# A change to a kernel

A Trainium2 kernel in raw Bass for eight cores. Each change is traced through the code before it is run; then its result is given, and at the end why.

## The inputs

From the reference program:

~~~python
D_MODEL = 1024
BATCH = 4
SEQ = 4096
DEPTH = 1
N_META = 16
CONV_WIDTH = D_MODEL
CONV_KERNEL = 31
POOL_WIDTH = D_MODEL
POOL_WINDOWS = (2, 4, 8, 16)
N_POOL_GROUPS = len(POOL_WINDOWS)
POOL_GROUP_DIM = POOL_WIDTH // N_POOL_GROUPS
N_BRANCHES = 2
D_FF = int(math.ceil(8 * D_MODEL / 3 / 256) * 256)
D_IN = 2 * CONV_WIDTH + POOL_WIDTH + N_BRANCHES * D_MODEL
RMS_EPS = 1e-6
LN_EPS = 1e-5
kernel_name = "hybrid_conv_pool_gated_encoder_block"
def setup_inputs(seed: int = 0) -> dict:
    key = jax.random.key(seed)
    ks = jax.random.split(key, 24)
    f32 = jnp.float32
    L, D = DEPTH, D_MODEL
    def nrm(k, shape, fan_in):
        return jax.random.normal(k, shape, f32) * (fan_in ** -0.5)
    def gain(k, shape):
        return 1.0 + 0.05 * jax.random.normal(k, shape, f32)
    return {
        "x": jax.random.normal(ks[0], (BATCH, SEQ, D), f32),
        "meta_tokens": jax.random.normal(ks[1], (N_META, D), f32),
        "g_mix": gain(ks[2], (L, D)),
        "w_in": nrm(ks[3], (L, D, D_IN), D),
        "b_gate": 0.02 * jax.random.normal(ks[4], (L, N_BRANCHES * D), f32),
        "w_dw": nrm(ks[5], (L, CONV_KERNEL, CONV_WIDTH), CONV_KERNEL),
        "b_dw": 0.02 * jax.random.normal(ks[6], (L, CONV_WIDTH), f32),
        "ln_g": gain(ks[7], (L, CONV_WIDTH)),
        "ln_b": 0.02 * jax.random.normal(ks[8], (L, CONV_WIDTH), f32),
        "w_conv_out": nrm(ks[9], (L, CONV_WIDTH, D), CONV_WIDTH),
        "w_pool": nrm(ks[10], (L, N_POOL_GROUPS, POOL_GROUP_DIM, POOL_GROUP_DIM), POOL_GROUP_DIM),
        "pool_scale": gain(ks[11], (L, POOL_WIDTH)),
        "w_pool_out": nrm(ks[12], (L, POOL_WIDTH, D), POOL_WIDTH),
        "w_o": nrm(ks[13], (L, D, D), D),
        "g_ffn": gain(ks[14], (L, D)),
        "w_ffn_gate": nrm(ks[15], (L, D, D_FF), D),
        "w_ffn_up": nrm(ks[16], (L, D, D_FF), D),
        "w_ffn_down": nrm(ks[17], (L, D_FF, D), D_FF),
        "g_final": gain(ks[18], (D,)),
    }
~~~

## The kernel

This version passes the check below. Parts that the changes do not touch are left out, as marked.

~~~python
import collections
import numpy as np
import concourse.bass as bass
import concourse.mybir as mybir
from concourse.bass_utils import run_bass_kernel_spmd
F32 = mybir.dt.float32
BF16 = mybir.dt.bfloat16
ALU = mybir.AluOpType
AF = mybir.ActivationFunctionType
D = 1024
KC = 8
SEQ = 4096
BATCH = 4
NMETA = 16
DFF = 2816
NFC = DFF // 128
NCORES = 8
TOK = 2048
TT = 512
NB = TOK // TT
HALO = 15
NPC = 5
PW = 416
EXT = NPC * PW
HE = EXT // 2
HP = PW // 2
NG = 16
KW = 31
WINS = (2, 4, 8, 16)
RMS_EPS = 1e-6
LN_EPS = 1e-5
NSLOT = 9
NZT = 21
PIECES = ((0, 256), (256, 256), (512, 256), (768, 416), (1184, 448), (1632, 448))
NX = len(PIECES)
RW = TOK // 2 + 12
RWP = 1040
HALVES = ((0, 1024), (1024, 1024))
S_W = 1040
FD_PARTS = ((0, 0, TT), (1, 0, TT), (2, 0, TT), (3, 0, 256), (3, 256, 256))
(PC_BGA, PC_BGB, PC_PSC, PC_GMIX, PC_GFFN, PC_GFIN) = range(0, 48, 8)
PC_BDW, PC_LNG, PC_LNB = 48, 64, 80
PC_COLS = 96
START = """q00 q01 q03 q02 a00 a01 a02 a03 S0 q11 n00 q10 n01 a10 q12 q13 a11 a12 t00 a13 t02 S1 t01 q23 n10 t03
# ... lines 45 to 48 left out
REACH = {0: (HALO // 2 - 1, PIECES[0][1]), NX - 1: (0, HALO + TOK + 7 - PIECES[-1][0])}
def window_steps(c):
    return max(1, WINS[c // 2].bit_length() - 1 + (WINS[c // 2] > 2))
def rix(g):
    return g % 2 + (4 if g // 2 == KC - 1 else 2 * (g // 2 % 2))
class Plan:
# ... lines 55 to 68 left out
    def put(self, *name):
        self.order.append(name)
    def pump(self, n):
        for _ in range(n):
            if self.bg:
                self.step(self.bg.popleft())
# ... lines 75 to 106 left out
    def load(self, n=1):
        for _ in range(n):
            if self.nld < len(self.weights):
                self.put("ld", self.nld)
                self.nld += 1
    def release(self, *names):
        for n in names:
            self.freed.append(n)
            self.load()
# ... lines 116 to 150 left out
    def windows_done(self, c):
        while ("w", c, 1, window_steps(c) - 1) in self.bg:
            self.step(self.bg.popleft())
    def vg(self, c):
        for p in range(NPC):
            self.put("vg", c, p)
            if p == 2:
                self.put("ao", c, 0)
            self.pump(1)
        self.put("ao", c, 1)
        self.release(f"gate{c}", f"val{c}")
    def conv(self, c):
        self.windows_done(c)
        for g in (2 * c, 2 * c + 1):
            for h in range(2):
                self.put("cv", g, h)
            self.put("acc", g)
            self.pump(1)
            if g + 4 < NG:
                self.put("cw", g + 4)
    def ztile(self, key):
        i, by = self.zfree.popleft()
        self.z[key] = i
        self.zfrom[key] = by
        return i
# ... lines 176 to 188 left out
        self.ztile("po3")
# ... lines 190 to 249 left out
    def gate(self, n, c, b):
        self.ztile((n, c, b))
        self.put(n, c, b)
    def pooled(self, c, b):
        while not self.zfree:
            self.pump(1)
        self.gate("B", c, b)
        self.put("P", c, b)
        self.pump(1)
    def merge(self, c, b):
        self.put("C", c, b)
        for n in "AB":
            self.zfree.append((self.z[n, c, b], ("C", c, b)))
    def fold(self, g):
        for ki in range(2):
            for h in range(2):
                self.put("fold", g, ki, h)
        if g == 1:
            self.zfree.append((self.z["po3"], ("fold", 1, 1, 1)))
            self.release("wpl1", "po2")
        else:
            self.release(f"wpl{g}", f"po{2 * g}", f"po{2 * g + 1}")
        self.pump(2)
    def stage_ffn(self):
# ... lines 274 to 301 left out
                self.put("wfd", j - 2)
        for b in range(3):
            self.put("h2", b)
        for n in range(len(FD_PARTS)):
            for c in range(KC):
                self.put("fd", n, c)
                if c == 1 and n > 0:
                    self.put("sp", n - 1)
                if c == (4 if n == 4 else 3) and n > 0:
                    self.put("on", n - 1)
                    if n == 1:
                        self.put("h2", 3)
        self.put("sp", 4)
        self.put("on", 4)
    def tiles_of(self, name):
        k = name[0]
        if k == "t":
            return [(name, [f"pool{name[2]}"])]
        if k == "vg":
            return [(("gt",) + name[1:], [f"gate{name[1]}"]), (("vl",) + name[1:], [f"val{name[1]}"])]
        if k in "AB":
            return [(name, [f"g{k}{name[1]}"])]
        if k == "C":
            return [(name, [f"co{name[1]}"])]
        if k == "fold":
            g = name[1]
            return [(name, [f"wpl{g}", f"po{2 * g}", f"po{2 * g + 1}"])]
        if k == "lnst":
            return [(("lm", name[1]), []), (("lq", name[1]), [])]
        if k == "wo":
            return [(name, [f"wo{name[2]}"])]
        if k == "gu":
            return [(("fg",) + name[1:], [f"fg{name[1]}"]), (("fu",) + name[1:], [f"fu{name[1]}"])]
        if k in ("S", "cv", "P", "rs", "fd", "sp"):
            return [(name, [])]
        return []
    def count(self):
        self.nth = {}
        kinds = collections.Counter()
        self.tile, self.bank, self.before, self.final = {}, {}, {}, {}
        had = {}
        ring = 0
        for name in self.order:
            kinds[name[0]] += 1
            self.nth[name] = kinds[name[0]]
            for key, weights in self.tiles_of(name):
                self.tile[key] = len(self.tile) + 1
                for w in weights:
                    self.final[w] = self.tile[key]
                if key[0] in ("S", "rs", "sp") or key in (("lm", 0), ("lq", 0)):
                    continue
                self.bank[key] = ring % 6
                self.before[key] = had.get(ring % 6)
                had[ring % 6] = key
                ring += 1
        self.slot, self.loads = {}, {}
        used = collections.Counter()
        where = list(range(NSLOT)) + [None] * len(self.weights)
        for n, w in enumerate(self.weights):
            s = n if n < NSLOT else self.slot[self.freed[n - NSLOT]]
            used[s] += 1
            self.slot[w] = s
            self.loads[w] = 16 * used[s]
class Queue:
    def __init__(self, engine):
        self.engine = engine
        self.passed = {}
    def wait_ge(self, sem, value):
        if value > self.passed.get(id(sem), 0):
            self.passed[id(sem)] = value
            self.engine.wait_ge(sem, value)
def build_nc():
    nc = bass.Bass("TRN2", target_bir_lowering=False)
    plan = Plan()
    nth, tile, z = plan.nth, plan.tile, plan.z
    def din(name, shape, dt=F32):
        return nc.dram_tensor(name, list(shape), dt, kind="ExternalInput")
# ... lines 379 to 389 left out
    ic_d = din("invc", [128, 32])
    cw_d = din("cw", [NG, 128, 512])
    pm_d = din("pmask", [128, 128])
    out_d = nc.dram_tensor("out", [NB, 128, KC * TT], F32, kind="ExternalOutput")
    r_d = nc.dram_tensor("rd", [2 * NB, TT], F32, kind="Internal")
    h1_d = nc.dram_tensor("h1d", [NB, 128, KC * TT], F32, kind="Internal")
    a_d = nc.dram_tensor("ad", [KC, 128, 2, HE], BF16, kind="Internal")
    top = nc.sbuf_top
    cur = [(nc.sbuf_base + 63) // 64 * 64]
    def at(name, shape, dt, off):
        t = nc.alloc_sbuf_tensor_at(name, list(shape), dt, offset=off)
        assert off + int(np.prod(shape[1:])) * mybir.dt.size(dt) <= top, (name, off, top)
        return t
    def reserve(nbytes):
        off = cur[0]
        cur[0] += (nbytes + 63) // 64 * 64
        assert cur[0] <= top, (cur[0], top)
        return off
    def alloc(name, shape, dt):
        return at(name, shape, dt, reserve(int(np.prod(shape[1:])) * mybir.dt.size(dt)))
    pc = alloc("pc_s", [128, PC_COLS], F32)
    ones = alloc("ones_s", [128, 128], F32)
    invc = alloc("invc_s", [128, 32], F32)
# ... lines 413 to 417 left out
    oB = reserve(KC * EXT * 4)
# ... lines 419 to 421 left out
    oZ = reserve(NZT * 2048)
# ... lines 423 to 435 left out
    pmask = at("pmask_s", [128, 128], F32, oW + 8192)
# ... lines 437 to 448 left out
    po3 = at("po3t", [128, 1024], BF16, oZ + z["po3"] * 2048)
    h1b = [at(f"h1b{i}", [128, KC, TT], F32, o) for i, o in enumerate((oM, oM + 16384, oZ + 16384, oW))]
    sq1 = [at(f"sq1_{i}", [128, TT], F32, oZ + i * 2048) for i in range(3)]
    ac1 = [at(f"ac1_{i}", [128, TT], F32, oZ + 6144 + i * 2048) for i in range(2)]
    sgf = [at(f"sgf{i}", [128, TT], F32, oZ + 10240 + i * 2048) for i in range(3)]
    vT = at("vT", [128, KC, TOK], BF16, oA)
    foff = [oM + i * 4096 for i in range(8)] + [oW + i * 4096 for i in range(4)] + \
           [oB + i * 4096 for i in range(10)]
    fT = [at(f"fT{j}", [128, TOK], BF16, foff[j]) for j in range(NFC)]
    FDB = NFC * 128 * 2
    fdoff = [oB + 40960 + i * FDB for i in range(4)] + [oZ + 16384 + i * FDB for i in range(4)]
    rq = [at(f"rq{i}", [128, 128], F32, oZ + 38912 + i * 512) for i in range(2)]
    rb = at("rb", [128, TT], F32, oZ + 38912 + 1024)
    wfd = [at(f"wfd{c}", [128, NFC, 128], BF16, fdoff[c]) for c in range(KC)]
    h2b = [at(f"h2b{i}", [128, KC, TT], F32, o) for i, o in enumerate((oA, oA + 16384, oS))]
    ps = [nc.alloc_psum_tensor(f"ps{i}", [128, 512], F32) for i in range(8)]
    sem = nc.alloc_semaphore
    d_x = [sem(f"d_x{i}") for i in range(NX)]
    d_pc, d_invc, d_pmask, d_po3, d_out = (sem(f"d_{n}") for n in ("pc", "invc", "pmask", "po3", "out"))
    d_slot = [sem(f"d_slot{i}") for i in range(NSLOT)]
    d_cw = [sem(f"d_cw{i}") for i in range(4)]
    d_ad = [sem(f"d_ad{i}") for i in range(4)]
# ... lines 471 to 473 left out
    d_h1 = [sem(f"d_h1{b}") for b in range(NB)]
    d_fd = [sem(f"d_fd{c}") for c in range(KC)]
    d_h2 = [sem(f"d_h2{i}") for i in range(3)]
    d_r = [sem("d_rstore"), sem("d_rload")]
    t_done = sem("t_done")
    a_sqx, a_rstd, a_psb, a_sg, a_conv, a_tanh, a_ln, a_silu, a_weff, a_sqh, a_rsh, a_gate, a_sqo, a_rso, a_take = (
        sem(f"a_{n}") for n in ("sqx", "rstd", "psb", "sg", "conv", "tanh", "ln", "silu", "weff", "sqh", "rsh", "gate",
                                "sqo", "rso", "take"))
    v_const, v_sqx, v_u, v_hb, v_win, v_a, v_acc, v_ln, v_weff, v_pool, v_merge, v_h1, v_v, v_f, v_h2, v_sumo, v_out = (
        sem(f"v_{n}") for n in ("const", "sqx", "u", "hb", "win", "a", "acc", "ln", "weff", "pool", "merge", "h1", "v",
                                "f", "h2", "sumo", "out"))
    g_sub, g_wps, g_sumh = (sem(f"g_{n}") for n in ("sub", "wps", "sumh"))
    e_rms, e_ln = eps[:, 0:1], eps[:, 1:2]
    def pcc(col, c):
        return pc[:, col + c:col + c + 1]
    def par(ap):
        return ap.rearrange("p (e x) -> p e x", e=2)
    def alt(ap):
        return ap.rearrange("p (x e) -> p e x", e=2)
    def w(name, k):
        return (po3 if name == "po3" else slot[plan.slot[name]])[:, k * 128:(k + 1) * 128]
    def wps(g, km):
        return slot[plan.slot[f"wpl{g}"]][:, km * 512:km * 512 + 256]
    def bank(key):
        if key in (("lm", 0), ("lq", 0)):
            return ps[6 if key[0] == "lm" else 7]
        return ps[plan.bank[key]]
    def normed(p, i):
        return 4 * nth["n", p, i // 4] - 3 + i % 4
    def full(p):
        return 4 * max(nth["n", p, 0], nth["n", p, 1])
    def adds_x(p, i):
        return nth["a", p, i] + sum(1 for q in (("q", 0, 2), ("q", 0, 3)) if plan.order.index(q) < plan.order.index(("a", p, i)))
    def squares_x(p, h):
        return nth["q", p, h] - sum(1 for q in (("q", 0, 2), ("q", 0, 3)) if plan.order.index(q) < plan.order.index(("q", p, h)))
    def reach(p):
        lo, hi = REACH.get(p, (0, PIECES[p][1]))
        return lo, hi, hi - lo
    W_AT = {}
# ... lines 513 to 516 left out
    def windows(c):
        return W_AT["w", c, 1, window_steps(c) - 1]
    def ln_at(h, g):
        n = 4
        for t in plan.order:
            if t[0] == "ln":
                n += (2 if t == ("ln", 1, 0) else 0) + (1 if t[2] in far(t[1]) else 2)
                if t == ("ln", h, g):
                    return n
    def far(h):
        return [g for g in range(NG) if (g % 3 if h else g % 2)]
    LN_ALL = max(ln_at(1, g) for g in range(NG))
    def sumh(b, c):
        return 7 * b + c
    def sumo(n, c):
        return 7 * n + c
    def acc_at(g, h, s):
        return 2 * g - 1 + s if g < NG - 2 else 2 * (NG - 3) + 4 * (g - NG + 2) + 2 * h + s + 1
    ACC_ALL = acc_at(NG - 1, 1, 1)
# ... lines 536 to 560 left out
            return v_f, nth[("gu",) + key[1:]]
        if k == "fd":
            return v_h2, nth[key]
    TANH = {}
    for t in plan.order:
        if t[0] in "AB":
            TANH[t] = len(TANH) + 1
    def z_free(key):
        by = plan.zfrom[key]
        if by is None:
            return v_acc, ACC_ALL
        if by[0] == "C":
            return v_merge, 2 * nth[by]
        if by[0] == "ln":
            return v_ln, ln_at(1, NG - 1) if by[1] else ln_at(0, NG - 1)
        if by[0] == "lncopy":
            return v_ln, ln_at(0, NG - 1) + 2
        return t_done, tile[by]
    def u_cols(b):
        x0 = (HALO + b % 2) // 2 + (b // 2) * TT
        return lambda k: uT[:, k, 1 - b % 2, x0:x0 + TT]
    def tensor(e):
        q = Queue(e)
        def empty(key):
            if plan.before[key] is not None:
                s, v = freed(plan.before[key])
                q.wait_ge(s, v)
        def loaded(name):
            if name == "po3":
                q.wait_ge(d_po3, 16)
            else:
                q.wait_ge(d_slot[plan.slot[name]], plan.loads[name])
        def chain(out, pairs):
            for i, (lhsT, rhs) in enumerate(pairs):
                m = e.matmul(out, lhsT=lhsT, rhs=rhs, start=i == 0, stop=i == len(pairs) - 1)
            m.then_inc(t_done, 1)
        def chain_of(out, pair):
            for i in range(KC):
                lhsT, rhs = pair(i)
                m = e.matmul(out, lhsT=lhsT, rhs=rhs, start=i == 0, stop=i == KC - 1)
            m.then_inc(t_done, 1)
        for t in plan.order:
# ... lines 603 to 616 left out
                def pair(i):
                    q.wait_ge(v_u, normed(p, i))
                    return w(f"pool{c}", i), uT[:, i, :, (o + lo) // 2:(o + hi) // 2]
# ... lines 620 to 649 left out
                def pair(i):
                    q.wait_ge(a_weff if c < 4 else v_weff, i + 1)
                    return weff[:, i, c * 128:(c + 1) * 128], mT[:, i, b % 2, (b // 2) * TT:(b // 2 + 1) * TT]
# ... lines 653 to 657 left out
                def pair(i):
                    q.wait_ge(d_rg[b // 2][i], 32)
                    return w(f"co{c}", i), actT[i][b]
# ... lines 661 to 683 left out
                def pair(i):
                    q.wait_ge(v_merge, 2 * nth["C", i, b])
                    return w(f"wo{c}", i), mrg[i][b]
# ... lines 687 to 693 left out
            elif k == "gu":
                _, j, b = t
                tok = slice(b * TT, (b + 1) * TT)
                for key, name in ((("fg", j, b), f"fg{j}"), (("fu", j, b), f"fu{j}")):
                    loaded(name)
                    empty(key)
                    def pair(i):
                        q.wait_ge(v_v, KC * b + i + 1)
                        return w(name, i), vT[:, i, tok]
                    chain_of(bank(key)[:], pair)
            elif k == "fd":
                _, n, c = t
                b, o, m = FD_PARTS[n]
                q.wait_ge(d_fd[c], 16)
                q.wait_ge(v_f, nth["gu", NFC - 1, b])
                empty(t)
                chain(bank(t)[:, 0:m], [(wfd[c][:, j, :], fT[j][:, b * TT + o:b * TT + o + m]) for j in range(NFC)])
            elif k == "sp":
                n = t[1]
                m = FD_PARTS[n][2]
                if n < 4:
                    q.wait_ge(v_sumo, sumo(n, 7))
                    q.wait_ge(a_rso, max(2 * n - 1, 0))
                    for j in range(4):
                        i = e.matmul(ps[6][32 * j:32 * j + 32, 0:m // 4], lhsT=ones[:, 0:32],
                                     rhs=ac1[n % 2][:, j * m // 4:(j + 1) * m // 4], start=True, stop=True,
                                     tile_position=(0, 32 * j))
                    i.then_inc(t_done, 1)
                else:
                    q.wait_ge(a_rso, 2 * n - 1)
                    q.wait_ge(v_sumo, sumo(n, 6))
                    e.matmul(ps[6][:, 0:m], lhsT=ones[:], rhs=ac1[n % 2][:, 0:m], start=True, stop=False)
                    q.wait_ge(a_sqo, KC * len(FD_PARTS))
                    e.matmul(ps[6][:, 0:m], lhsT=ones[:], rhs=sq1[(KC - 1) % 3][:, 0:m], start=False,
                             stop=True).then_inc(t_done, 1)
    def scalar(e):
        q = Queue(e)
        def act(out, in_, func, bias=None, scale=1.0):
            if bias is None:
                return e.activation(out=out, in_=in_, func=func, scale=scale)
            return e.activation(out=out, in_=in_, func=func, scale=scale, bias=bias)
        q.wait_ge(v_const, 3)
        act(warm[:], e_rms, AF.Ln, bias=e_rms)
        for t in plan.order:
            k = t[0]
            if k == "q":
                _, p, h = t
                if p > 0 or h < 2:
                    o, n = PIECES[p]
                    q.wait_ge(d_x[p], 16)
                    act(sqx[:, 2 * h:2 * h + 2, o:o + n], xb[p][:, 2 * h:2 * h + 2, :], AF.Square).then_inc(a_sqx, 1)
            elif k == "S":
                p = t[1]
# ... lines 747 to 813 left out
                        q.wait_ge(t_done, tile["rs", b - 2])
# ... lines 815 to 831 left out
            elif k == "gu":
# ... lines 833 to 835 left out
                if nth[t] > 3:
                    q.wait_ge(v_f, nth[t] - 3)
                act(sgf[(nth[t] - 1) % 3][:], bank(key)[:], AF.Silu).then_inc(a_gate, 1)
            elif k == "fd":
                _, n, c = t
                b, o, m = FD_PARTS[n]
                q.wait_ge(v_h2, nth[t])
                if c == 0:
                    if n > 1:
                        q.wait_ge(t_done, tile["sp", n - 2])
                    out = ac1[n % 2]
                else:
                    if c > 3:
                        q.wait_ge(v_sumo, sumo(n, c - 3))
                    elif n > 0:
                        q.wait_ge(v_sumo, sumo(n - 1, {1: 7, 2: 5, 3: 6}[c]))
                    out = sq1[c % 3]
                act(out[:, 0:m], h2b[b % 3][:, c, o:o + m], AF.Square).then_inc(a_sqo, 1)
            elif k == "sp":
                n = t[1]
                m = FD_PARTS[n][2]
                q.wait_ge(t_done, tile[t])
                if n < 4:
                    if n > 0:
                        q.wait_ge(d_r[0], 16 * n)
                    act(rq[0][:, 0:m // 4], ps[6][:, 0:m // 4], AF.Ln, bias=e_rms).then_inc(a_rso, 1)
                    q.wait_ge(a_rso, 2 * n + 1)
                    act(rq[1][:, 0:m // 4], rq[0][:, 0:m // 4], AF.Exp, scale=-0.5).then_inc(a_rso, 1)
                else:
                    q.wait_ge(v_sumo, sumo(n, 6))
                    act(sq1[0][:, 0:m], ps[6][:, 0:m], AF.Ln, bias=e_rms).then_inc(a_rso, 1)
                    q.wait_ge(a_rso, 2 * n + 1)
                    q.wait_ge(v_out, KC * n)
                    act(ps[7][:, 0:m], sq1[0][:, 0:m], AF.Exp, scale=-0.5).then_inc(a_take, 1)
            elif k == "on":
                n = t[1]
                if n < 4:
                    m = FD_PARTS[n][2]
                    q.wait_ge(d_r[1], 16 * (n + 1))
                    if n > 0:
                        q.wait_ge(v_out, KC * n)
                    act(ps[7][:, 0:m], rb[:, 0:m], AF.Copy).then_inc(a_take, 1)
    def vector(e):
        q = Queue(e)
        def tt(out, a, b, op):
            return e.tensor_tensor(out=out, in0=a, in1=b, op=op)
        def stt(out, a, s, b, op0, op1):
            return e.scalar_tensor_tensor(out=out, in0=a, scalar=s, in1=b, op0=op0, op1=op1)
        e.memset(ones[:], 1.0 / D).then_inc(v_const, 1)
        e.memset(eps[:, 0:1], RMS_EPS).then_inc(v_const, 1)
        e.memset(eps[:, 1:2], LN_EPS).then_inc(v_const, 1)
        done = collections.Counter()
        used = [0, 0]
        def window(c, half, s):
# ... lines 890 to 895 left out
            own = alt(psb[c][:, HALO + t0:HALO + t0 + n])
            q.wait_ge(a_psb, nth["t", NX - 1 if half else 3, c])
            if wd == 2:
                tt(m, alt(psb[c][:, lo:lo + n]), own, ALU.subtract).then_inc(v_win, 1)
                done["win"] += 1
                return
# ... lines 902 to 922 left out
        for t in plan.order:
# ... lines 924 to 1038 left out
            elif k == "vn":
                _, b, c = t
                q.wait_ge(a_rsh, 2 * (b + 1))
                q.wait_ge(v_h1, nth["wo", b, c])
                stt(vT[:, c, b * TT:(b + 1) * TT], h1b[b][:, c, :], pcc(PC_GFFN, c), ps[7][:], ALU.mult,
                    ALU.mult).then_inc(v_v, 1)
            elif k == "gu":
                _, j, b = t
                key = ("fu", j, b)
                q.wait_ge(t_done, tile[key])
                q.wait_ge(a_gate, nth[t])
                if j < 12:
                    q.wait_ge(d_h1[(0, 1, 3)[j // 4]], 16)
                tt(fT[j][:, b * TT:(b + 1) * TT], bank(key)[:], sgf[(nth[t] - 1) % 3][:], ALU.mult).then_inc(v_f, 1)
            elif k == "fd":
                _, n, c = t
                b, o, m = FD_PARTS[n]
                x = h2b[b % 3][:, c, o:o + m]
                q.wait_ge(t_done, tile[t])
                q.wait_ge(d_h2[b % 3], 16 * (b // 3 + 1))
                tt(x, bank(t)[:, 0:m], x, ALU.add).then_inc(v_h2, 1)
                if c > 0 and (n, c) != (4, KC - 1):
                    a = ac1[n % 2][:, 0:m]
                    q.wait_ge(a_sqo, nth[t])
                    q.wait_ge(v_sumo, sumo(n, c - 1))
                    tt(a, a, sq1[c % 3][:, 0:m], ALU.add).then_inc(v_sumo, 1)
            elif k == "on":
                n = t[1]
                b, o, m = FD_PARTS[n]
                q.wait_ge(a_take, n + 1)
                q.wait_ge(v_h2, KC * (n + 1))
                for c in range(KC):
                    x = h2b[b % 3][:, c, o:o + m]
                    stt(x, x, pcc(PC_GFIN, c), ps[7][:, 0:m], ALU.mult, ALU.mult).then_inc(v_out, 1)
    def gpsimd(e):
        q = Queue(e)
        source = {}
        for c in range(KC):
# ... lines 1077 to 1083 left out
        for t in plan.order:
            k = t[0]
            if k == "x":
                p = t[1]
                if p:
                    o, n = PIECES[p]
                    e.dma_start(out=xb[p][:].rearrange("p k t -> p (k t)"),
                                in_=xp_d.ap()[:, KC * o:KC * (o + n)]).then_inc(d_x[p], 16)
            elif k == "ld":
                name = plan.weights[t[1]]
# ... lines 1094 to 1110 left out
                    q.wait_ge(t_done, tile["cv", g - 4, 1])
# ... lines 1112 to 1124 left out
            elif k == "sub":
                _, h, g = t
                d = d_sb[g][:, h * TT:(h + 1) * TT]
                q.wait_ge(v_ln, 1 if h == 0 else 2)
                e.tensor_tensor(out=d, in0=d, in1=zt[z["mean", h]][:], op=ALU.subtract).then_inc(g_sub, 1)
            elif k == "xr":
                b = t[1]
                if b == 0:
                    q.wait_ge(t_done, tile["P", 7, 3])
                    e.dma_start(out=h1b[0][:].rearrange("p k t -> p (k t)"), in_=xr_d.ap()[0]).then_inc(d_xr[0], 16)
            elif k == "wo":
                _, b, c = t
                if c > 0:
                    a = ac1[b % 2][:]
                    q.wait_ge(a_sqh, nth[t])
                    q.wait_ge(g_sumh, sumh(b, c - 1))
                    e.tensor_tensor(out=a, in0=a, in1=sq1[c % 3][:], op=ALU.add).then_inc(g_sumh, 1)
            elif k == "wfd":
                c = t[1]
                q.wait_ge(t_done, tile["wo", NB - 1, KC - 1])
                if c > 3:
                    q.wait_ge(d_h1[2], 16)
                e.dma_start(out=wfd[c][:].rearrange("p j m -> p (j m)"), in_=w_fd.ap()[c]).then_inc(d_fd[c], 16)
    def sync(e):
        q = Queue(e)
        e.dma_start(out=xb[0][:].rearrange("p k t -> p (k t)"), in_=xp_d.ap()[:, 0:KC * PIECES[0][1]]).then_inc(d_x[0], 16)
        e.dma_start(out=pc[:], in_=pc_d.ap()).then_inc(d_pc, 16)
        e.dma_start(out=invc[:], in_=ic_d.ap()).then_inc(d_invc, 16)
        for t in plan.order:
            k = t[0]
            if k == "setup":
                q.wait_ge(v_u, KC * NX)
                e.dma_start(out=pmask[:], in_=pm_d.ap()).then_inc(d_pmask, 16)
            elif k == "im":
                c = t[1]
                for h in range(2):
                    q.wait_ge(d_ad[2 * (c % 2) + h], 16 * (c // 2 + 1))
                if c == 1:
                    q.wait_ge(v_win, max(windows(6), windows(7)))
                elif c == KC - 1:
                    q.wait_ge(v_win, max(W_AT.values()))
                    for h in range(2):
                        q.wait_ge(d_ad[h], 16 * 4)
                for g in (2 * c, 2 * c + 1):
                    if 1 < c < KC - 1:
                        q.wait_ge(t_done, tile["cv", g - 4, 1])
# ... lines 1171 to 1175 left out
            elif k == "si":
                _, h, c = t
                q.wait_ge(a_silu, 2 * nth[t])
                for g in (2 * c, 2 * c + 1):
                    r0 = 64 * (g % 2)
                    e.dma_start(out=cell[c][r0:r0 + 64, :, h, 1, :], in_=actX[g][h]).then_inc(d_rg[h][c], 16)
            elif k == "xr":
# ... lines 1183 to 1185 left out
                if b:
                    q.wait_ge(t_done, tile["P", 7, 3])
                    if b == 2:
                        q.wait_ge(v_merge, 2 * nth["C", 7, 3])
                    e.dma_start(out=h1b[b][:].rearrange("p k t -> p (k t)"), in_=xr_d.ap()[b]).then_inc(d_xr[b], 16)
            elif k == "vn":
                _, b, c = t
                if c == KC - 1:
                    q.wait_ge(v_v, KC * (b + 1))
                    e.dma_start(out=h1_d.ap()[b], in_=h1b[b][:].rearrange("p k t -> p (k t)")).then_inc(d_h1[b], 16)
            elif k == "h2":
                b = t[1]
                q.wait_ge(d_h1[b], 16)
                q.wait_ge(t_done, tile["fu", NFC - 1, 3])
                if b == 3:
                    q.wait_ge(d_out, 16)
                e.dma_start(out=h2b[b % 3][:].rearrange("p k t -> p (k t)"), in_=h1_d.ap()[b]).then_inc(d_h2[b % 3], 16)
            elif k == "sp":
                n = t[1]
                m = FD_PARTS[n][2]
                if n < 4:
                    q.wait_ge(a_rso, 2 * n + 2)
                    e.dma_start(out=r_d.ap()[n:n + 1, 0:m].rearrange("o (j m) -> (o j) m", j=4),
                                in_=rq[1][0::32, 0:m // 4]).then_inc(d_r[0], 16)
                    q.wait_ge(d_r[0], 16 * (n + 1))
                    if n > 0:
                        q.wait_ge(a_take, n)
                    e.dma_start(out=rb[:, 0:m], in_=bass.AP(r_d, n * TT, [[0, 128], [1, m]])).then_inc(d_r[1], 16)
            elif k == "on":
                n = t[1]
                b, o, m = FD_PARTS[n]
                if m == TT:
                    q.wait_ge(v_out, KC * (n + 1))
                    e.dma_start(out=out_d.ap()[b], in_=h2b[b % 3][:].rearrange("p k t -> p (k t)")).then_inc(d_out, 16)
                else:
                    for c in range(0, KC, 2):
                        q.wait_ge(v_out, KC * n + c + 2)
                        e.dma_start(out=out_d.ap()[b].rearrange("p (k t) -> p k t", k=KC)[:, c:c + 2, o:o + m],
                                    in_=h2b[b % 3][:, c:c + 2, o:o + m]).then_inc(d_out, 16)
        q.wait_ge(d_out, 16 * (3 + 2 * 4))
    with nc.Block() as block:
        block.tensor(tensor)
        block.scalar(scalar)
# ... lines 1229 to 1232 left out
def _cols(wm, n):
    k = wm.shape[0] // 128
    return np.ascontiguousarray(wm.reshape(k, 128, n, 128).transpose(2, 1, 0, 3)).reshape(n, 128, k * 128)
def _host_inputs(inputs):
# ... lines 1237 to 1239 left out
    def arr(name):
        return np.asarray(inputs[name], f32)[0]
    def fm(v):
        return np.asarray(v, f32).reshape(KC, 128).T
    pc = np.zeros((128, PC_COLS), f32)
# ... lines 1245 to 1257 left out
    pmask = np.zeros((128, 128), f32)
    pmask[0::2, 0::2] = 1.0 / D
    pmask[1::2, 1::2] = 1.0 / D
    T = SEQ + NMETA
    w_pool = arr("w_pool")
    shared = {
# ... lines 1264 to 1269 left out
        "w_ffn_gate": _cols(arr("w_ffn_gate"), NFC),
        "w_ffn_up": _cols(arr("w_ffn_up"), NFC),
        "w_ffn_down": _cols(arr("w_ffn_down"), 8),
        "pc": pc, "pmask": pmask, "cw": cw.reshape(NG, 128, 512),
    }
    maps = []
    for core in range(NCORES):
# ... lines 1277 to 1283 left out
        invc = np.zeros((128, 32), f32)
# ... lines 1285 to 1300 left out
        maps.append(m)
    return maps
def _gather(results, core):
    o = np.asarray(results[core]["out"]).reshape(2, 2, 128, KC, TT)
    return o.transpose(0, 4, 1, 3, 2).reshape(TOK, D)
_NC_CACHE = {}
def kernel(**inputs):
    maps = _host_inputs(inputs)
    if "nc" not in _NC_CACHE:
        _NC_CACHE["nc"] = build_nc()
    nc = _NC_CACHE["nc"]
    res = run_bass_kernel_spmd(nc, maps, core_ids=list(range(NCORES)))
    out = np.empty((BATCH, SEQ, D), np.float32)
    for core in range(NCORES):
        b, half = core // 2, core % 2
        out[b, half * TOK:(half + 1) * TOK] = _gather(res.results, core)
    return out
~~~

## The check

Each version is built for the chip and then run in the instruction-level simulator with its race detector on. The run must end, and the outputs must be finite and agree with the reference within bounds. A version can fail by a data race, a semaphore race, a deadlock, NaN or inf, wrong values, a read of memory that it has not written, or a refusal by the build. The simulator fills memory that was never written with NaN and refuses most reads of bytes that still belong to an earlier tile.

## Change 1, to the kernel above

~~~diff
--- before.py
+++ after.py
@@ -37,7 +37,12 @@
 RWP = 1040
 HALVES = ((0, 1024), (1024, 1024))
 S_W = 1040
-FD_PARTS = ((0, 0, TT), (1, 0, TT), (2, 0, TT), (3, 0, 256), (3, 256, 256))
+LT = 128
+LO = TT - LT
+FD_PARTS = ((0, 0, TT), (1, 0, TT), (2, 0, TT), (3, 0, LO))
+NP = len(FD_PARTS)
+TMW = 256
+NTM = D // TMW
 (PC_BGA, PC_BGB, PC_PSC, PC_GMIX, PC_GFFN, PC_GFIN) = range(0, 48, 8)
 PC_BDW, PC_LNG, PC_LNB = 48, 64, 80
 PC_COLS = 96
@@ -302,17 +307,24 @@
                 self.put("wfd", j - 2)
         for b in range(3):
             self.put("h2", b)
-        for n in range(len(FD_PARTS)):
+        self.put("lastw",)
+        for n in range(NP):
             for c in range(KC):
                 self.put("fd", n, c)
                 if c == 1 and n > 0:
                     self.put("sp", n - 1)
-                if c == (4 if n == 4 else 3) and n > 0:
+                if c == 3 and n > 0:
                     self.put("on", n - 1)
                     if n == 1:
                         self.put("h2", 3)
-        self.put("sp", 4)
-        self.put("on", 4)
+        for i in range(NTM):
+            self.put("tm", i)
+            if i == 0:
+                self.put("sp", NP - 1)
+            if i < NTM - 1:
+                self.put("pr", i)
+        self.put("pr", NTM - 1)
+        self.put("fin",)
     def tiles_of(self, name):
         k = name[0]
         if k == "t":
@@ -332,7 +344,7 @@
             return [(name, [f"wo{name[2]}"])]
         if k == "gu":
             return [(("fg",) + name[1:], [f"fg{name[1]}"]), (("fu",) + name[1:], [f"fu{name[1]}"])]
-        if k in ("S", "cv", "P", "rs", "fd", "sp"):
+        if k in ("S", "cv", "P", "rs", "fd", "sp", "tm"):
             return [(name, [])]
         return []
     def count(self):
@@ -390,7 +402,10 @@
     ic_d = din("invc", [128, 32])
     cw_d = din("cw", [NG, 128, 512])
     pm_d = din("pmask", [128, 128])
-    out_d = nc.dram_tensor("out", [NB, 128, KC * TT], F32, kind="ExternalOutput")
+    gf_d = din("gfin", [1, D])
+    out_d = nc.dram_tensor("out", [NB - 1, 128, KC * TT], F32, kind="ExternalOutput")
+    oute_d = nc.dram_tensor("out_e", [128, KC * LO], F32, kind="ExternalOutput")
+    outt_d = nc.dram_tensor("out_t", [LT, D], F32, kind="ExternalOutput")
     r_d = nc.dram_tensor("rd", [2 * NB, TT], F32, kind="Internal")
     h1_d = nc.dram_tensor("h1d", [NB, 128, KC * TT], F32, kind="Internal")
     a_d = nc.dram_tensor("ad", [KC, 128, 2, HE], BF16, kind="Internal")
@@ -455,16 +470,22 @@
     foff = [oM + i * 4096 for i in range(8)] + [oW + i * 4096 for i in range(4)] + \
            [oB + i * 4096 for i in range(10)]
     fT = [at(f"fT{j}", [128, TOK], BF16, foff[j]) for j in range(NFC)]
-    FDB = NFC * 128 * 2
-    fdoff = [oB + 40960 + i * FDB for i in range(4)] + [oZ + 16384 + i * FDB for i in range(4)]
     rq = [at(f"rq{i}", [128, 128], F32, oZ + 38912 + i * 512) for i in range(2)]
     rb = at("rb", [128, TT], F32, oZ + 38912 + 1024)
-    wfd = [at(f"wfd{c}", [128, NFC, 128], BF16, fdoff[c]) for c in range(KC)]
+    wfd4 = [at(f"wfd{i}", [128, 4, NFC, 128], BF16, o) for i, o in enumerate((oB + 40960, oZ + 16384))]
+    wfd = [wfd4[c // 4][:, c % 4] for c in range(KC)]
+    xt = [at("xt0", [LT, 3 * TMW], F32, oB + 63488), at("xt1", [LT, TMW], F32, oZ + 41984)]
+    gt = at("gt", [LT, D], F32, oZ + 10240)
+    tst = at("tst", [LT, NTM, 6], F32, oZ + 14336)
+    tmv = at("tmv", [LT, 2], F32, oZ + 14464)
+    tb = at("tb", [LT, 1], F32, oZ + 14496)
+    tl = at("tl", [LT, 1], F32, oZ + 14528)
+    tr = at("tr", [LT, 1], F32, oZ + 14560)
     h2b = [at(f"h2b{i}", [128, KC, TT], F32, o) for i, o in enumerate((oA, oA + 16384, oS))]
     ps = [nc.alloc_psum_tensor(f"ps{i}", [128, 512], F32) for i in range(8)]
     sem = nc.alloc_semaphore
     d_x = [sem(f"d_x{i}") for i in range(NX)]
-    d_pc, d_invc, d_pmask, d_po3, d_out = (sem(f"d_{n}") for n in ("pc", "invc", "pmask", "po3", "out"))
+    d_pc, d_invc, d_pmask, d_po3, d_out, d_xt, d_gt = (sem(f"d_{n}") for n in ("pc", "invc", "pmask", "po3", "out", "xt", "gt"))
     d_slot = [sem(f"d_slot{i}") for i in range(NSLOT)]
     d_cw = [sem(f"d_cw{i}") for i in range(4)]
     d_ad = [sem(f"d_ad{i}") for i in range(4)]
@@ -476,13 +497,13 @@
     d_h2 = [sem(f"d_h2{i}") for i in range(3)]
     d_r = [sem("d_rstore"), sem("d_rload")]
     t_done = sem("t_done")
-    a_sqx, a_rstd, a_psb, a_sg, a_conv, a_tanh, a_ln, a_silu, a_weff, a_sqh, a_rsh, a_gate, a_sqo, a_rso, a_take = (
+    a_sqx, a_rstd, a_psb, a_sg, a_conv, a_tanh, a_ln, a_silu, a_weff, a_sqh, a_rsh, a_gate, a_sqo, a_rso, a_take, a_tr, a_tm = (
         sem(f"a_{n}") for n in ("sqx", "rstd", "psb", "sg", "conv", "tanh", "ln", "silu", "weff", "sqh", "rsh", "gate",
-                                "sqo", "rso", "take"))
-    v_const, v_sqx, v_u, v_hb, v_win, v_a, v_acc, v_ln, v_weff, v_pool, v_merge, v_h1, v_v, v_f, v_h2, v_sumo, v_out = (
+                                "sqo", "rso", "take", "tr", "tm"))
+    v_const, v_sqx, v_u, v_hb, v_win, v_a, v_acc, v_ln, v_weff, v_pool, v_merge, v_h1, v_v, v_f, v_h2, v_sumo, v_out, v_tm, v_tmo = (
         sem(f"v_{n}") for n in ("const", "sqx", "u", "hb", "win", "a", "acc", "ln", "weff", "pool", "merge", "h1", "v",
-                                "f", "h2", "sumo", "out"))
-    g_sub, g_wps, g_sumh = (sem(f"g_{n}") for n in ("sub", "wps", "sumh"))
+                                "f", "h2", "sumo", "out", "tm", "tmo"))
+    g_sub, g_wps, g_sumh, g_tm = (sem(f"g_{n}") for n in ("sub", "wps", "sumh", "tm"))
     e_rms, e_ln = eps[:, 0:1], eps[:, 1:2]
     def pcc(col, c):
         return pc[:, col + c:col + c + 1]
@@ -528,6 +549,8 @@
     LN_ALL = max(ln_at(1, g) for g in range(NG))
     def sumh(b, c):
         return 7 * b + c
+    def xt_at(i):
+        return xt[0][:, i * TMW:(i + 1) * TMW] if i < 3 else xt[1][:]
     def sumo(n, c):
         return 7 * n + c
     def acc_at(g, h, s):
@@ -561,6 +584,8 @@
             return v_f, nth[("gu",) + key[1:]]
         if k == "fd":
             return v_h2, nth[key]
+        if k == "tm":
+            return v_tm, 2 * key[1] + 1
     TANH = {}
     for t in plan.order:
         if t[0] in "AB":
@@ -711,21 +736,22 @@
             elif k == "sp":
                 n = t[1]
                 m = FD_PARTS[n][2]
-                if n < 4:
-                    q.wait_ge(v_sumo, sumo(n, 7))
-                    q.wait_ge(a_rso, max(2 * n - 1, 0))
+                q.wait_ge(v_sumo, sumo(n, 7))
+                q.wait_ge(a_rso, max(2 * n - 1, 0))
+                if n < NP - 1:
                     for j in range(4):
                         i = e.matmul(ps[6][32 * j:32 * j + 32, 0:m // 4], lhsT=ones[:, 0:32],
                                      rhs=ac1[n % 2][:, j * m // 4:(j + 1) * m // 4], start=True, stop=True,
                                      tile_position=(0, 32 * j))
                     i.then_inc(t_done, 1)
                 else:
-                    q.wait_ge(a_rso, 2 * n - 1)
-                    q.wait_ge(v_sumo, sumo(n, 6))
-                    e.matmul(ps[6][:, 0:m], lhsT=ones[:], rhs=ac1[n % 2][:, 0:m], start=True, stop=False)
-                    q.wait_ge(a_sqo, KC * len(FD_PARTS))
-                    e.matmul(ps[6][:, 0:m], lhsT=ones[:], rhs=sq1[(KC - 1) % 3][:, 0:m], start=False,
-                             stop=True).then_inc(t_done, 1)
+                    chain(ps[6][:, 0:m], [(ones[:], ac1[n % 2][:, 0:m])])
+            elif k == "tm":
+                i = t[1]
+                empty(t)
+                wide = wfd4[i // 2][:, 2 * (i % 2):2 * (i % 2) + 2]
+                chain(bank(t)[:, 0:TMW].rearrange("p (c m) -> p c m", c=2),
+                      [(fT[j][:, 3 * TT + LO:4 * TT], wide[:, :, j, :]) for j in range(NFC)])
     def scalar(e):
         q = Queue(e)
         def act(out, in_, func, bias=None, scale=1.0):
@@ -855,32 +881,45 @@
                 n = t[1]
                 m = FD_PARTS[n][2]
                 q.wait_ge(t_done, tile[t])
-                if n < 4:
+                if n < NP - 1:
                     if n > 0:
                         q.wait_ge(d_r[0], 16 * n)
                     act(rq[0][:, 0:m // 4], ps[6][:, 0:m // 4], AF.Ln, bias=e_rms).then_inc(a_rso, 1)
                     q.wait_ge(a_rso, 2 * n + 1)
                     act(rq[1][:, 0:m // 4], rq[0][:, 0:m // 4], AF.Exp, scale=-0.5).then_inc(a_rso, 1)
                 else:
-                    q.wait_ge(v_sumo, sumo(n, 6))
                     act(sq1[0][:, 0:m], ps[6][:, 0:m], AF.Ln, bias=e_rms).then_inc(a_rso, 1)
                     q.wait_ge(a_rso, 2 * n + 1)
                     q.wait_ge(v_out, KC * n)
                     act(ps[7][:, 0:m], sq1[0][:, 0:m], AF.Exp, scale=-0.5).then_inc(a_take, 1)
             elif k == "on":
                 n = t[1]
-                if n < 4:
-                    m = FD_PARTS[n][2]
-                    q.wait_ge(d_r[1], 16 * (n + 1))
-                    if n > 0:
-                        q.wait_ge(v_out, KC * n)
-                    act(ps[7][:, 0:m], rb[:, 0:m], AF.Copy).then_inc(a_take, 1)
+                m = FD_PARTS[n][2]
+                q.wait_ge(d_r[1], 16 * (n + 1))
+                if n > 0:
+                    q.wait_ge(v_out, KC * n)
+                act(ps[7][:, 0:m], rb[:, 0:m], AF.Copy).then_inc(a_take, 1)
+            elif k == "fin":
+                q.wait_ge(v_tm, 2 * NTM + 2)
+                act(tl[:], tmv[:, 1:2], AF.Ln, bias=tb[:]).then_inc(a_tr, 1)
+                q.wait_ge(a_tr, 1)
+                act(tr[:], tl[:], AF.Exp, scale=-0.5).then_inc(a_tr, 1)
+                q.wait_ge(a_tr, 2)
+                for i in range(2):
+                    q.wait_ge(g_tm, i + 1)
+                    act(xt_at(i), xt_at(i), AF.Copy, scale=tr[:]).then_inc(a_tm, 1)
     def vector(e):
         q = Queue(e)
         def tt(out, a, b, op):
             return e.tensor_tensor(out=out, in0=a, in1=b, op=op)
         def stt(out, a, s, b, op0, op1):
             return e.scalar_tensor_tensor(out=out, in0=a, scalar=s, in1=b, op0=op0, op1=op1)
+        def add_square(n, c):
+            m = FD_PARTS[n][2]
+            a = ac1[n % 2][:, 0:m]
+            q.wait_ge(a_sqo, nth["fd", n, c])
+            q.wait_ge(v_sumo, sumo(n, c - 1))
+            tt(a, a, sq1[c % 3][:, 0:m], ALU.add).then_inc(v_sumo, 1)
         e.memset(ones[:], 1.0 / D).then_inc(v_const, 1)
         e.memset(eps[:, 0:1], RMS_EPS).then_inc(v_const, 1)
         e.memset(eps[:, 1:2], LN_EPS).then_inc(v_const, 1)
@@ -1057,11 +1096,10 @@
                 q.wait_ge(t_done, tile[t])
                 q.wait_ge(d_h2[b % 3], 16 * (b // 3 + 1))
                 tt(x, bank(t)[:, 0:m], x, ALU.add).then_inc(v_h2, 1)
-                if c > 0 and (n, c) != (4, KC - 1):
-                    a = ac1[n % 2][:, 0:m]
-                    q.wait_ge(a_sqo, nth[t])
-                    q.wait_ge(v_sumo, sumo(n, c - 1))
-                    tt(a, a, sq1[c % 3][:, 0:m], ALU.add).then_inc(v_sumo, 1)
+                if c == 0 and n > 0:
+                    add_square(n - 1, KC - 1)
+                elif c > 1:
+                    add_square(n, c - 1)
             elif k == "on":
                 n = t[1]
                 b, o, m = FD_PARTS[n]
@@ -1070,6 +1108,33 @@
                 for c in range(KC):
                     x = h2b[b % 3][:, c, o:o + m]
                     stt(x, x, pcc(PC_GFIN, c), ps[7][:, 0:m], ALU.mult, ALU.mult).then_inc(v_out, 1)
+            elif k == "tm":
+                i = t[1]
+                if i == 0:
+                    add_square(NP - 1, KC - 1)
+                    q.wait_ge(d_xt, 128)
+                q.wait_ge(t_done, tile[t])
+                tt(xt_at(i), bank(t)[:, 0:TMW], xt_at(i), ALU.add).then_inc(v_tm, 1)
+                q.wait_ge(v_tm, 2 * i + 1)
+                e.bn_stats(out=tst[:, i, :], in_=xt_at(i)).then_inc(v_tm, 1)
+                if i == NTM - 1:
+                    q.wait_ge(v_tm, 2 * NTM)
+                    e.bn_aggr(out=tmv[:], in_=tst[:].rearrange("p a b -> p (a b)")).then_inc(v_tm, 1)
+                    q.wait_ge(v_tm, 2 * NTM + 1)
+                    stt(tb[:], tmv[:, 0:1], tmv[:, 0:1], e_rms, ALU.mult, ALU.add).then_inc(v_tm, 1)
+            elif k == "pr":
+                i = t[1]
+                b, o, m = FD_PARTS[NP - 1]
+                q.wait_ge(a_take, NP)
+                q.wait_ge(v_h2, KC * NP)
+                for c in (2 * i, 2 * i + 1):
+                    x = h2b[b % 3][:, c, o:o + m]
+                    stt(x, x, pcc(PC_GFIN, c), ps[7][:, 0:m], ALU.mult, ALU.mult).then_inc(v_out, 1)
+            elif k == "fin":
+                q.wait_ge(d_gt, 16)
+                q.wait_ge(a_tr, 2)
+                for i in range(2, NTM):
+                    stt(xt_at(i), xt_at(i), tr[:], gt[:, i * TMW:(i + 1) * TMW], ALU.mult, ALU.mult).then_inc(v_tmo, 1)
     def gpsimd(e):
         q = Queue(e)
         source = {}
@@ -1145,6 +1210,13 @@
                 if c > 3:
                     q.wait_ge(d_h1[2], 16)
                 e.dma_start(out=wfd[c][:].rearrange("p j m -> p (j m)"), in_=w_fd.ap()[c]).then_inc(d_fd[c], 16)
+            elif k == "tm":
+                i = t[1]
+                if i < 2:
+                    q.wait_ge(d_gt, 16)
+                    q.wait_ge(v_tm, 2 * i + 2)
+                    e.tensor_tensor(out=xt_at(i), in0=xt_at(i), in1=gt[:, i * TMW:(i + 1) * TMW],
+                                    op=ALU.mult).then_inc(g_tm, 1)
     def sync(e):
         q = Queue(e)
         e.dma_start(out=xb[0][:].rearrange("p k t -> p (k t)"), in_=xp_d.ap()[:, 0:KC * PIECES[0][1]]).then_inc(d_x[0], 16)
@@ -1193,6 +1265,16 @@
                 if c == KC - 1:
                     q.wait_ge(v_v, KC * (b + 1))
                     e.dma_start(out=h1_d.ap()[b], in_=h1b[b][:].rearrange("p k t -> p (k t)")).then_inc(d_h1[b], 16)
+                if (b, c) == (NB - 1, KC - 1):
+                    q.wait_ge(d_h1[b], 16)
+                    q.wait_ge(t_done, tile["wo", b, c])
+                    for k8 in range(KC):
+                        x = xt_at(k8 // 2)[:, k8 % 2 * 128:k8 % 2 * 128 + 128]
+                        src = bass.AP(h1_d, (b * 128 * KC + k8) * TT + LO, [[1, LT], [KC * TT, 128]])
+                        e.dma_start(out=x, in_=src, allow_slow_non_contiguous=True).then_inc(d_xt, 16)
+            elif k == "lastw":
+                q.wait_ge(v_f, NFC * NB)
+                e.dma_start(out=gt[:], in_=bass.AP(gf_d, 0, [[0, LT], [1, D]])).then_inc(d_gt, 16)
             elif k == "h2":
                 b = t[1]
                 q.wait_ge(d_h1[b], 16)
@@ -1203,7 +1285,7 @@
             elif k == "sp":
                 n = t[1]
                 m = FD_PARTS[n][2]
-                if n < 4:
+                if n < NP - 1:
                     q.wait_ge(a_rso, 2 * n + 2)
                     e.dma_start(out=r_d.ap()[n:n + 1, 0:m].rearrange("o (j m) -> (o j) m", j=4),
                                 in_=rq[1][0::32, 0:m // 4]).then_inc(d_r[0], 16)
@@ -1214,15 +1296,21 @@
             elif k == "on":
                 n = t[1]
                 b, o, m = FD_PARTS[n]
-                if m == TT:
-                    q.wait_ge(v_out, KC * (n + 1))
-                    e.dma_start(out=out_d.ap()[b], in_=h2b[b % 3][:].rearrange("p k t -> p (k t)")).then_inc(d_out, 16)
-                else:
-                    for c in range(0, KC, 2):
-                        q.wait_ge(v_out, KC * n + c + 2)
-                        e.dma_start(out=out_d.ap()[b].rearrange("p (k t) -> p k t", k=KC)[:, c:c + 2, o:o + m],
-                                    in_=h2b[b % 3][:, c:c + 2, o:o + m]).then_inc(d_out, 16)
-        q.wait_ge(d_out, 16 * (3 + 2 * 4))
+                q.wait_ge(v_out, KC * (n + 1))
+                e.dma_start(out=out_d.ap()[b], in_=h2b[b % 3][:].rearrange("p k t -> p (k t)")).then_inc(d_out, 16)
+            elif k == "pr":
+                c = 2 * t[1]
+                b, o, m = FD_PARTS[NP - 1]
+                q.wait_ge(v_out, KC * (NP - 1) + c + 2)
+                e.dma_start(out=oute_d.ap().rearrange("p (k t) -> p k t", k=KC)[:, c:c + 2, :],
+                            in_=h2b[b % 3][:, c:c + 2, o:o + m]).then_inc(d_out, 16)
+            elif k == "fin":
+                q.wait_ge(a_tm, 2)
+                e.dma_start(out=outt_d.ap()[:, 0:2 * TMW], in_=xt[0][:, 0:2 * TMW]).then_inc(d_out, 16)
+                for i in range(2, NTM):
+                    q.wait_ge(v_tmo, i - 1)
+                    e.dma_start(out=outt_d.ap()[:, i * TMW:(i + 1) * TMW], in_=xt_at(i)).then_inc(d_out, 16)
+        q.wait_ge(d_out, 16 * (NP - 1 + KC // 2 + 1 + NTM - 2))
     with nc.Block() as block:
         block.tensor(tensor)
         block.scalar(scalar)
@@ -1270,6 +1358,7 @@
         "w_ffn_gate": _cols(arr("w_ffn_gate"), NFC),
         "w_ffn_up": _cols(arr("w_ffn_up"), NFC),
         "w_ffn_down": _cols(arr("w_ffn_down"), 8),
+        "gfin": np.asarray(inputs["g_final"], f32).reshape(1, D),
         "pc": pc, "pmask": pmask, "cw": cw.reshape(NG, 128, 512),
     }
     maps = []
@@ -1301,7 +1390,11 @@
         maps.append(m)
     return maps
 def _gather(results, core):
-    o = np.asarray(results[core]["out"]).reshape(2, 2, 128, KC, TT)
+    o = np.empty((NB, 128, KC, TT), np.float32)
+    o[:NB - 1] = np.asarray(results[core]["out"]).reshape(NB - 1, 128, KC, TT)
+    o[NB - 1, :, :, :LO] = np.asarray(results[core]["out_e"]).reshape(128, KC, LO)
+    o[NB - 1, :, :, LO:] = np.asarray(results[core]["out_t"]).reshape(LT, KC, 128).transpose(2, 1, 0)
+    o = o.reshape(2, 2, 128, KC, TT)
     return o.transpose(0, 4, 1, 3, 2).reshape(TOK, D)
 _NC_CACHE = {}
 def kernel(**inputs):
~~~

### Trace

1. The diff, in order.
 - Constants: `FD_PARTS` goes from 5 parts to 4 and the last is `(3, 0, LO)`, LO=384; NP=4, TMW=256, NTM=4.
 - `stage_ffn`: adds `lastw`, four `tm`, four `pr`, `fin`; one `sp` per part; `on` only for parts 0 to 2.
 - `tiles_of`: `tm` becomes a ring tile.
 - DRAM: `gfin`, smaller `out`, new `out_e` and `out_t`.
 - SBUF: `wfd4` replaces eight `wfd` tensors; new `xt`, `gt`, `tst`, `tmv`, `tb`, `tl`, `tr` in old regions.
 - Semaphores: d_xt, d_gt, a_tr, a_tm, v_tm, v_tmo, g_tm.
 - Helpers: `xt_at`; a `freed` case for `tm`.
 - Tensor: `sp` waits, `tm` matmuls. Scalar: `sp`, `on`, `fin`. Vector: `add_square` delayed by one chunk, `tm`, `pr`, `fin`. GpSimd: two gain products. Sync: xt, gt and output loads and stores. Host: `gfin`, `_gather`.

2. Addresses. A `wfd4` tensor is 4·22·128·2 = 22528 bytes. The first spans oB+40960 to oB+63488, the old places of chunks 0 to 3; the second spans oZ+16384 to oZ+38912. `xt0` is 3072 bytes, oB+63488 to 66560; oB is 8·2080·4 = 66560, an exact fit. `rq` is 38912 to 39936, `rb` 39936 to 41984, `xt1` 41984 to 43008, and oZ holds 21·2048 = 43008. `gt` is 10240 to 14336, on `sgf[0]` and `sgf[1]`; `tst` and the small tiles run from 14336 to 14564, inside `sgf[2]`. `ac1` ends at 10240. The new names are disjoint from each other.

3. Are the aliased bytes free when they are written? `gt` waits `q.wait_ge(v_f, NFC * NB)` = 88, the last multiply that reads `sgf`. `tst` is written on Vector after a wait on `t_done` for `tm`; the tensor queue had waited for the last `v_f` of block 3 before `fd`, so the `sgf[2]` reads are finished too. `xt` loads follow `d_h1[3]` = 16 and `t_done` of `wo(3,7)`. That `wo` waits on the merges, so z slot 20's tiles are past use. The tail of oB may have earlier names in left-out lines; the printed flow after the last `wo` uses only `fT` (to oB+40960) and `wfd` there. Closed as far as printed.

4. Does the transposed load fetch the right data? h1d element (b,p,k,t) is b·128·8·512 + p·4096 + k·512 + t. The AP offset `(b * 128 * KC + k8) * TT + LO` with steps [1,128] and [4096,128] gives token t=384+i on partitions and feature p along the row. For k8=0 the destination is `xt_at(0)[:,0:128]`; for k8=5, `xt_at(2)[:,128:256]`; for k8=7, `xt1[:,128:256]`. Element-sized descriptors number 16384 per DMA, 1024 per engine at k=16; the Trainium skill puts the limit at 65,535 per engine. Eight DMAs share d_xt, but the sole wait is for the full 128, so partial counts cannot satisfy it. The store to DRAM is complete by d_h1[3].

5. The delayed `add_square`. Part 0: c=0 and 1 add nothing; c=2 adds chunk 1; c=7 adds chunk 6; part 1's c=0 adds chunk 7. Counts reach 7 per part, matching `sumo`. Part 3's chunk 7 is added at `tm` 0, giving 28. Could Scalar overwrite a square early? At (n,4) it waits sumo(n,1), set during Vector's (n,2). At (1,1) it writes `sq1[1]`, last used by chunk 7 (7%3=1), and waits sumo(0,7)=7. At (1,2) it waits 5 and at (1,3) it waits 6, the right users. `ac1[0]` for part 2 waits for sp(0). Vector at (n,c) for c>1 needs a_sqo of (n,c-1), which depends only on work earlier in the plan's order, so there is no cycle.

6. `sp`. Tensor issues sp(n-1) after fd(n,1) and waits 7n, supplied at Vector's fd(n,0). For sp(3): v_sumo 28, a_rso 5, which is the Ln of sp(2), the reader of `ps[6]`. Scalar lost its wait on sumo(3,6) before writing `sq1[0]`; is that open? `t_done` of sp(3) follows v_sumo 28, so chunk 6's add is complete. It then waits a_rso 7 and v_out 24, the last `on(2)` read of `ps[7]`. Closed.

7. `tm` matmuls. lhsT is `fT[j][:, 1920:2048]`, 128 tokens; rhs is `wide[:, :, j, :]`, [128,2,128]; the output is 256 fp32 in one bank, 1024 bytes. i=0 takes chunks 0,1; i=1 takes 2,3; i=2 takes `wfd4[1]` 0,1; i=3 takes chunks 6,7. d_fd for all eight and v_f were already waited on this queue by `fd`. Ring banks 0 to 5 avoid `ps[6]` and `ps[7]`. `empty` uses v_h2 for an `fd` predecessor. `freed` gives 2i+1, the add that reads the bank. One chain of 22 has a single start.

8. Statistics. The v_tm values are 1,2 for i=0, 5,6 for i=2, 7,8 for i=3, 9 after `bn_aggr`, 10 after the stt. Each dependent Vector instruction waits on its producer, which the skill requires since the drain does not protect a read-after-write. tb = mean² + eps, and Ln takes variance + tb, so exp(-0.5·) is the rsqrt of mean square plus eps; population variance from `bn_aggr` is needed, and the Trainium skill does not say more of that instruction. Scalar waits 10, then a_tr 1 and 2 before `tr` is used.

9. Final scaling. GpSimd multiplies i=0 after v_tm 2 and i=1 after v_tm 4, each past its `bn_stats` read, SBUF only, with d_gt waited. Scalar waits g_tm 1 and 2 and applies `tr` through Copy; the skill allows a per-partition pointer scale. Vector handles i=2,3 after d_gt and a_tr 2, and `xt` was complete at v_tm 9. The four slices are disjoint.

10. `pr` and stores. a_take gets three from `on` and one from sp(3): 4. v_out goes 24 to 26, 28, 30, 32; sync waits 24+c+2, matching. `fin` waits a_tm 2, then v_tmo 1 and 2. d_out: 3 + 4 + 1 + 2 = 10 DMAs, equal to the final wait's 3+4+1+2. The `h2` 3 wait on d_out 16 still has only one store issued before it.

11. Progress at the tail: tensor runs tm0, sp3, tm1. Vector's tm0 does the last add first, so sp3 can go; Scalar's sp3 then releases `pr` 0. d_xt was issued back in `vn`, d_gt after v_f 88. No loop closes on itself. Rows 384 to 511 of block 3 come from `out_t`; its reshape (128,8,128) transposed gives (feature, chunk, token), as the gather needs.

12. Weighing. No fault was found. The riskiest new access is the `xt` load into the tails of oB and oZ, closed by the waits on `d_h1[b]` and `t_done` of `wo(3,7)`. Residual risk lies in left-out users of oB's tail and in builder acceptance of the strided DMA and the statistics operands. The forecast is a pass.

Verdict before the run: it passes the check (chance of passing: 84 in 100).

### Result

The version passed the check.

## Why change 1 passed

A near version read memory that it had not written, or went out of bounds:

~~~text
RuntimeError: Attempt to read data for sbuf tensor wfdq0_199 (id: 162) accessed memory that's potentially conflicting with
  - wfd0_191 (line 415, 
~~~

From that version to this one:

~~~diff
--- before.py
+++ after.py
@@ -471,10 +471,8 @@
            [oB + i * 4096 for i in range(10)]
     fT = [at(f"fT{j}", [128, TOK], BF16, foff[j]) for j in range(NFC)]
-    FDB = NFC * 128 * 2
-    fdoff = [oB + 40960 + i * FDB for i in range(4)] + [oZ + 16384 + i * FDB for i in range(4)]
     rq = [at(f"rq{i}", [128, 128], F32, oZ + 38912 + i * 512) for i in range(2)]
     rb = at("rb", [128, TT], F32, oZ + 38912 + 1024)
-    wfd = [at(f"wfd{c}", [128, NFC, 128], BF16, fdoff[c]) for c in range(KC)]
-    wfd4 = [at(f"wfdq{i}", [128, 4, NFC, 128], BF16, fdoff[4 * i]) for i in range(2)]
+    wfd4 = [at(f"wfd{i}", [128, 4, NFC, 128], BF16, o) for i, o in enumerate((oB + 40960, oZ + 16384))]
+    wfd = [wfd4[c // 4][:, c % 4] for c in range(KC)]
     xt = [at("xt0", [LT, 3 * TMW], F32, oB + 63488), at("xt1", [LT, TMW], F32, oZ + 41984)]
     gt = at("gt", [LT, D], F32, oZ + 10240)
~~~

The easiest place to break was the down-projection weights, which two kinds of instruction now read in different shapes. `fd` takes one chunk as `wfd[c][:, j, :]`; `tm` takes two chunks at once as `wide[:, :, j, :]`. The passing version allocates only `wfd4` and makes the chunk a view of it: `wfd = [wfd4[c // 4][:, c % 4] for c in range(KC)]`. The `wfd` DMA on GpSimd therefore writes the same tensor that the `tm` matmul reads, and the tensor queue has already waited `d_fd` for all eight chunks in `fd`.

The near version allocated the bytes twice: eight `wfd{c}` tensors and two `wfdq{i}` tensors at `fdoff[4 * i]`, that is oB+40960 and oZ+16384. The addresses agree and the DMAs fill them, yet the writes belong to `wfd0` while the read goes through `wfdq0`. The message reports that clash: a read of `wfdq0_199` in memory potentially conflicting with `wfd0_191`. The rule is the checker's, and the message shows it at work: it refuses most reads of bytes that still belong to another tensor, this one among them, so here they must be read through the tensor that owns them. The reader is likely the first `tm` matmul, the first user of `wfd4[0]`; the message does not name the instruction. On a chip the bytes would be the right ones (not run).

The trace in hindsight. The forecast was right. Step 1 records the deciding fact, that `wfd4` replaces the eight `wfd` tensors, but the trace draws nothing from it. Step 2 places "a `wfd4` tensor" at 22528 bytes on the old chunks' places, and step 7 adds that all eight `d_fd` were waited on that queue. No step asks under which tensor the DMA wrote those bytes, which is what separates the two versions; the trace named the `xt` load as the riskiest access instead. Recounted: 4·22·128·2 = 22528, `sumo` 28, `a_take` 4, and 3+4+1+2 = 10 stores. Step 3 rested on left-out lines for earlier users of oB's tail, and the result settles that for the simulator, as it does the builder's acceptance of the strided load; step 8 rested on unstated behaviour of `bn_aggr`, where the result shows only that the outputs agree within bounds.

To carry over. When a change reads existing SBUF bytes in a wider shape, check that the reader's access is a view of the very tensor that the DMA writes, not a second tensor allocated at the same offset.
